# A change to a kernel

A Trainium2 kernel in raw Bass. Each change is traced through the code before it is run; then its result is given, and at the end why.

## The inputs

From the reference program:

~~~python
D_MODEL = 1024
BATCH = 1
SEQ = 256
DEPTH = 1
SC_WIDTH = D_MODEL
CONV_K = 3
GMLP_WIDTH = D_MODEL
GMLP_GROUPS = 8
GMLP_GROUP_DIM = GMLP_WIDTH // GMLP_GROUPS
CHUNK = 128
N_EXPERTS = 32
TOP_K = 4
D_FF = D_MODEL
SWIGLU_LIMIT = 7.0
SWIGLU_ALPHA = 1.702
MOE_BLOCK = 256
NORM_EPS = 1e-6
D_IN = 3 * SC_WIDTH + 2 * GMLP_WIDTH + 2 * D_MODEL
kernel_name = "hybrid_conv_gmlp_moe_adaln_trunk"
_drawn_inputs = setup_inputs
def setup_inputs(seed: int = 0) -> dict:
    key = jax.random.key(seed)
    ks = jax.random.split(key, 19)
    def nrm(k, shape, std):
        return jax.random.normal(k, shape, jnp.float32) * std
    return {
        "x": nrm(ks[0], (BATCH, SEQ, D_MODEL), 1.0),
        "c": nrm(ks[1], (BATCH, D_MODEL), 1.0),
        "w_ada": nrm(ks[2], (DEPTH, D_MODEL, 6 * D_MODEL), 0.5 * D_MODEL ** -0.5),
        "b_ada": nrm(ks[3], (DEPTH, 6 * D_MODEL), 0.1),
        "norm_mix_g": 1.0 + nrm(ks[4], (DEPTH, D_MODEL), 0.05),
        "w_in": nrm(ks[5], (DEPTH, D_MODEL, D_IN), D_MODEL ** -0.5),
        "conv_w": nrm(ks[6], (DEPTH, CONV_K, SC_WIDTH), CONV_K ** -0.5),
        "w_spatial": nrm(ks[7], (DEPTH, GMLP_GROUPS, CHUNK, CHUNK), CHUNK ** -0.5),
        "b_spatial": 1.0 + nrm(ks[8], (DEPTH, GMLP_GROUPS, CHUNK), 0.1),
        "ln_v_g": 1.0 + nrm(ks[9], (DEPTH, GMLP_WIDTH), 0.05),
        "w_out": nrm(ks[10], (DEPTH, D_MODEL, D_MODEL), D_MODEL ** -0.5),
        "norm_ffn_g": 1.0 + nrm(ks[11], (DEPTH, D_MODEL), 0.05),
        "router_w": nrm(ks[12], (DEPTH, D_MODEL, N_EXPERTS), D_MODEL ** -0.5),
        "router_b": nrm(ks[13], (DEPTH, N_EXPERTS), 0.01),
        "w_gate_up": nrm(ks[14], (DEPTH, N_EXPERTS, D_MODEL, 2 * D_FF), D_MODEL ** -0.5),
        "b_gate_up": nrm(ks[15], (DEPTH, N_EXPERTS, 2 * D_FF), 0.02),
        "w_down": nrm(ks[16], (DEPTH, N_EXPERTS, D_FF, D_MODEL), D_FF ** -0.5),
        "b_down": nrm(ks[17], (DEPTH, N_EXPERTS, D_MODEL), 0.02),
        "final_norm_g": 1.0 + nrm(ks[18], (D_MODEL,), 0.05),
    }
def setup_inputs(seed=0):
    import zlib
    import numpy as np
    out = dict(_drawn_inputs(seed))
    spreads = {}
    factors = {'b_spatial': 3.601, 'ln_v_g': 6.097, 'router_b': 11.754, 'b_gate_up': 8.0, 'b_down': 8.0}
    for name, (base, spread) in spreads.items():
        noise = np.random.default_rng([zlib.crc32(name.encode()), seed]).standard_normal(out[name].shape)
        drawn = base * np.exp(spread * noise) if base else spread * noise
        out[name] = __import__('jax').numpy.asarray(drawn.astype(out[name].dtype))
    for name, factor in factors.items():
        out[name] = (out[name] * factor).astype(out[name].dtype)
    return out
~~~

## The kernel

This version passes the check below. Parts that the changes do not touch are left out, as marked.

~~~python
import concourse.bass as bass
from concourse import mybir
from contextlib import ExitStack
def hybrid_trunk(nc, x_in, c_in, w_ada, b_ada, norm_mix_g, w_in, conv_w, w_spatial, b_spatial, ln_v_g,
                 w_out, norm_ffn_g, router_w, router_b, w_gate_up, b_gate_up, w_down, b_down,
                 final_norm_g, out):
    f32r = mybir.dt.float32r
    f32, i32, u32, bf16 = mybir.dt.float32, mybir.dt.int32, mybir.dt.uint32, mybir.dt.bfloat16
    ALU, ACT, AX = mybir.AluOpType, mybir.ActivationFunctionType, mybir.AxisListType
    ds = bass.ds
    P = 128
    DEPTH, D, D_IN = w_in.shape
    T = x_in.shape[1]
    E = router_w.shape[2]
    FF = w_down.shape[2]
    NG = w_spatial.shape[1]
    TOP_K = 4
    LIMIT, ALPHA, EPS = 7.0, 1.702, 1e-6
    TA = T // P
    KT = D // P
    HALF = 512
    NH = D // HALF
    CAP = 32
    MAXR = T // CAP
    NQ = P // CAP
    QC = D // NQ
    KQ = QC // P
    ALL_ROUNDS = T * TOP_K // CAP + E
# ... lines 29 to 55 left out
    with ctx:
        def sb(name, shape, dt=f32):
            return ctx.enter_context(nc.sbuf_tensor(name, shape, dt))
        def sem(name):
            return ctx.enter_context(nc.semaphore(name))
# ... lines 61 to 79 left out
        HV = sb("HV", [P, TA, D])
        mod = sb("mod", [P, 3, HALF])
        EW = sb("EW", [P, 3 * HALF])
        b_gu = sb("b_gu", [P, HALF])
        ident = sb("ident", [P, P])
        iota = sb("iota", [P, CAP])
        pos = sb("pos", [P, TA, E])
        wts = sb("wts", [P, TA, E])
        cols = sb("cols", [P, 7 * KT])
        stat = sb("stat", [P, 64])
# ... lines 90 to 111 left out
        hf = tmp[:, D:3 * D].rearrange("p (k t) -> p k t", t=T)
        rows = EW[0:7 * KT, HALF:HALF + P]
        row_sum = stat[:, 58:59]
        gffn = EW[0:64, 2 * HALF:3 * HALF]
        gffn_all = EW[:, 2 * HALF:3 * HALF]
        gate = [sig, stmp]
        b_dn = EW[:, 0:HALF]
        part = EW[:, 2 * HALF:2 * HALF + T]
        wT = EW[:, 2 * HALF + T:2 * HALF + 2 * T]
        onehot = mod[:, 0, 0:8 * E].rearrange("p (n e) -> p n e", e=E)
        logits = mod[:, 0, 8 * E:10 * E].rearrange("p (a e) -> p a e", a=TA)
        mask = mod[:, 0, 10 * E:11 * E].bitcast(bf16).rearrange("p (a e) -> p a e", a=TA)
        top = mod[:, 0, 12 * E:12 * E + 16].rearrange("p (a j) -> p a j", a=TA)
        topi = mod[:, 0, 12 * E + 16:12 * E + 32].bitcast(u32).rearrange("p (a j) -> p a j", a=TA)
        topf = mod[:, 0, 12 * E + 32:12 * E + 48].rearrange("p (a j) -> p a j", a=TA)
        topw = mod[:, 0, 12 * E + 48:12 * E + 56].rearrange("p (a j) -> p a j", a=TA)
        negm = mod[:, 0, 12 * E + 56:12 * E + 58]
        esum = mod[:, 0, 12 * E + 58:12 * E + 60]
# ... lines 130 to 136 stand in the diff
        key, key_turned, ahead, rank_row, hit_id, hit_more = [order_row(i) for i in range(6)]
        id_row, more_row, unit_row, upto, passed, hit_round, round_row = [order_row(6 + i) for i in range(7)]
        rank_col, id_col, more_col, owner, expert_col, place_rank = [stat[:, 51 + i:52 + i] for i in range(6)]
        rounds = mod[0:1, 1, 0:6 * E + 1].bitcast(i32)
        pcol = stat[:, 50:51]
        n_rounds = rounds[:, 0:E]
        freed = rounds[:, E:2 * E]
        total = rounds[:, 2 * E:2 * E + 1]
        expert_of = rounds[:, 3 * E:3 * E + ALL_ROUNDS + 1]
        expert_at = rounds[:, 5 * E + 1:6 * E + 1]
        UNITS = 6
        PLACE = ("spare", 2, 0, 8, 9, 1, 3, 4, 5, 6, 7, "trio")
        TURN = 2
        TURNS = (E - 2) // TURN
        USES = TURN * UNITS // SLOTS
        assert TURNS * TURN + 2 == E and USES * SLOTS == TURN * UNITS and SLOTS == EARLY + 2 == len(PLACE)
# ... lines 153 to 161 left out
        def down_row(u, k):
            return unit_pair(u)[:, k // KQ, (k % KQ) * D:(k % KQ + 1) * D]
        def paired(v):
            return v.rearrange("p (c q) -> p q c", q=KQ)
        def halves(v):
            return v.rearrange("p (q c) -> p q c", q=KQ)
        work = trio[:, 1, :]
        S = work[:, 0:256].rearrange("p (a s) -> p a s", a=TA)
        Sw = work[:, 256:512].rearrange("p (a s) -> p a s", a=TA)
        gfq = work[:, 640:640 + QC]
        sel = work[:, 896:896 + P].rearrange("p (j s) -> p j s", j=4)
        hg = work[:, 1024:1024 + QC]
        hTg = work[:, 1280:1280 + QC].rearrange("p (q s) -> p q s", q=KQ)
        actT = work[:, 1536:1536 + QC].rearrange("p (q s) -> p q s", q=KQ)
# ... lines 176 to 182 stand in the diff
        GU, Ub, Db, Xb = B[4], B[5], B[6], B[7]
        G = GU[:, 0:QC]
        ranks = B[4][:, 0:3 * E]
        s_x = sem("s_x"); s_rows = sem("s_rows"); s_bada_rest = sem("s_bada_rest"); s_first = [sem(f"s_first{c}") for c in range(PARTS)]; s_aside = [sem(f"s_aside{r}") for r in range(2)]; s_gffn = sem("s_gffn")
        s_ws = sem("s_ws"); s_bs = sem("s_bs"); s_lng = sem("s_lng"); s_rw = sem("s_rw")
        s_bgu = sem("s_bgu"); s_bdn = sem("s_bdn"); s_gfin = sem("s_gfin"); s_out = sem("s_out")
# ... lines 189 to 192 left out
        dve_step = sem("dve_step")
# ... lines 194 to 206 left out
        hh_ready = sem("hh_ready"); hl_ready = sem("hl_ready")
        mix_done = sem("mix_done"); gm_sb = sem("gm_sb")
        x2_ready = sem("x2_ready"); xs_ready = sem("xs_ready"); x2_sq = sem("x2_sq"); x2_var = sem("x2_var"); x2_std = sem("x2_std")
        fs_row = sem("fs_row"); fs_done = sem("fs_done"); fh_done = sem("fh_done")
        fhT_done = sem("fhT_done"); fhT_ready = sem("fhT_ready"); shl_done = sem("shl_done"); shl_ready = sem("shl_ready"); h2_ready = sem("h2_ready"); h2T_done = sem("h2T_done"); h2T_act = sem("h2T_act"); h2T_dve = sem("h2T_dve")
# ... lines 212 to 218 stand in the diff
        gathered = sem("gathered"); hg_ready = sem("hg_ready"); hTg_done = sem("hTg_done")
        hTg_ready = sem("hTg_ready"); gu_done = sem("gu_done"); gmin_ready = sem("gmin_ready")
        sig_ready = sem("sig_ready"); gs_ready = sem("gs_ready"); swT_done = sem("swT_done")
        swT_ready = sem("swT_ready"); clip_done = sem("clip_done")
        act_ready = sem("act_ready"); actT_done = sem("actT_done"); actT_ready = sem("actT_ready")
        down_done = sem("down_done"); released = sem("released")
        y_all = sem("y_all"); x3_sq = sem("x3_sq"); x3_var = sem("x3_var"); x3_std = sem("x3_std"); o_ready = sem("o_ready"); xg_ready = sem("xg_ready"); oa_ready = sem("oa_ready"); rst_ready = sem("rst_ready")
# ... lines 226 to 229 left out
        gu_v = w_gate_up[0].rearrange("e (g p q) n -> e g p (q n)", p=P, q=KQ)
        dn_v = w_down[0].rearrange("e (h g p q) n -> e h p g (q n)", h=2, p=P, q=KQ)
        bgu_v = b_gate_up[0].rearrange("e (s g c) -> g e s c", s=2, g=NQ)
        SS, VAR, STD, RST = 0, 4, 6, 8
        VS, NMU, VSS, VVAR, VSTD, VRST = 10, 14, 16, 18, 20, 22
        SS2, VAR2, STD2, RST2 = 24, 30, 32, 34
        SS3, VAR3, STD3, RST3 = 36, 42, 44, 46
        WARM = 49
        EPS_AT = 48
# ... lines 239 to 276 left out
        def _(sp):
            sp.dma_start(x_sb[:, :, :], x_in[0].rearrange("(a p) n -> p a n", p=P)).then_inc(s_x, 16)
            for n, (kind, s, h) in enumerate(units):
# ... lines 280 to 310 left out
                if n == split_units[3]:
                    for j in range(4):
                        sp.dma_start(mod[32 * j:32 * j + 32, 1:3, :], ba[j][1:3].partition_broadcast(32)).then_inc(s_bada_rest, 16)
                if n == split_units[5]:
# ... lines 315 to 322 left out
                    for i in range(TA * NH):
                        h_dn = i % NH
                        sp.dma_start(b_dn[E * i:E * i + E, :], b_down[0][:, h_dn * HALF:(h_dn + 1) * HALF]).then_inc(s_bdn, 16)
            def load(u, e):
# ... lines 327 to 329 left out
                else:
                    sp.dma_start(unit_pair(u), dn_v[e, j - NQ]).then_inc(s_unit[u % SLOTS], 16)
# ... lines 332 to 350 left out
            load(10, 1)
            sp.wait_ge(x_added, 1)
            load(11, 1)
            def freed_before(q):
# ... lines 355 to 369 stand in the diff
            before, e = next_expert(E - 1 - TURN, UNITS, last=True)
            u = UNITS * E - 1
            sp.wait_ge(released, before + UNITS)
            for g, s_half in enumerate((s_unit[u % SLOTS], s_last)):
                sp.dma_start(unit_pair(u)[:, g, :], dn_v[e, 1, :, g, :]).then_inc(s_half, 16)
# ... lines 375 to 384 stand in the diff
            done = [0]
            def one(ins, signal):
                ins.then_inc(pool_step, 1)
                done[0] += 1
                pool.wait_ge(pool_step, done[0])
                if signal is not None:
                    pool.nop().then_inc(signal, 1)
            G_ = nc.gpsimd
            one(G_.memset(ident[:, :], 0.0), None)
            one(G_.affine_select(out=ident[:, :], in_=ident[:, :], compare_op=ALU.not_equal, fill=1.0,
                                 base=0, pattern=[[-1, P]], channel_multiplier=1), c_ident)
            one(G_.iota(iota[:, :], pattern=[[1, CAP]], base=0, channel_multiplier=0,
                        allow_small_or_imprecise_dtypes=True), c_iota)
            one(G_.iota(pcol, pattern=[[1, 1]], base=0, channel_multiplier=1,
                        allow_small_or_imprecise_dtypes=True), c_pcol)
            one(G_.memset(stat[:, EPS_AT:EPS_AT + 1], EPS), c_eps)
            pool.wait_ge(s_ws, 16)
            one(G_.affine_select(out=ws_nat, in_=ws_nat, compare_op=ALU.is_ge, fill=0.0,
                                 base=0, pattern=[[0, NG], [-1, P]], channel_multiplier=1), ws_masked)
            one(G_.memset(below, 1.0), None)
            one(G_.affine_select(out=below, in_=below, compare_op=ALU.is_gt, fill=0.0,
                                 base=0, pattern=[[1, P]], channel_multiplier=-1), None)
            one(G_.memset(ones, 1.0), None)
            one(G_.memset(stack, 0.0), None)
            for j in range(4):
                v = stack[32 * j:32 * j + 32, :]
                one(G_.affine_select(out=v, in_=v, compare_op=ALU.not_equal, fill=1.0,
                                     base=0, pattern=[[-1, E]], channel_multiplier=1), c_late if j == 3 else None)
            pool.wait_ge(lg_done, 1)
            one(G_.memset(yw, 0.0), y_zero)
            one(G_.memset(SwT, 0.0), y_zero)
            one(G_.iota(handicap, pattern=[[-1, E]], base=0, channel_multiplier=0,
                        allow_small_or_imprecise_dtypes=True), None)
            for q in range(FIXED):
                one(G_.memset(handicap[:, q:q + 1], float(E * E * (FIXED - q))), None)
            one(G_.iota(rank_at[:, 0:FIXED], pattern=[[1, FIXED]], base=0, channel_multiplier=0,
# ... lines 421 to 429 stand in the diff
        def _(act):
            A = nc.scalar.activation
            act.dma_start(rows[4 * KT:5 * KT, :], c_in[0].rearrange("(k p) -> k p", p=P)).then_inc(s_rows, 16)
            act.dma_start(rows[0:KT, :], norm_mix_g[0].rearrange("(k p) -> k p", p=P)).then_inc(s_rows, 16)
            act.dma_start(rows[KT:4 * KT, :], conv_w[0].rearrange("j (k p) -> (j k) p", p=P)).then_inc(s_rows, 16)
            act.dma_start(rows[5 * KT:7 * KT, :], b_ada[0][0:2 * D].rearrange("(k p) -> k p", p=P)).then_inc(s_rows, 16)
            act.wait_ge(cols_ready, 1)
            A(cT, cols[:, 4 * KT:5 * KT], ACT.Silu).then_inc(silu_done, 1)
            act.wait_ge(s_x, 16)
            for a in range(TA):
                A(junk[a], x_sb[:, a, :], ACT.Square, accum_out=stat[:, SS + a:SS + a + 1]).then_inc(x_sq, 1)
            act.wait_ge(x_var, 1)
            A(stat[:, STD:STD + TA], stat[:, VAR:VAR + TA], ACT.Sqrt).then_inc(x_std, 1)
            def split_high(j, cs=None):
                n = split_units[j]
                src = raw_slot(n).rearrange("p (k n) -> p k n", k=KT)
                for c in range(pieces[j]) if cs is None else cs:
# ... lines 447 to 452 left out
                    A(part_of(wh[j % 2], c, j), part_of(src, c, j), ACT.Copy).then_inc(split_h, 1)
            for side in range(PARTS):
# ... lines 455 to 458 left out
                for k in (k0 + 2, k0 + 3):
                    A(hf[:, k, :], B[k // 2][:, T * (k % 2):T * (k % 2) + T], ACT.Identity,
                      scale=scm[:, k:k + 1], bias=shm[:, k:k + 1]).then_inc(hT_act, 1)
                act.wait_ge(hT_dve, 2 * side + 2)
                A(two_of(hh, 2 * side), two_of(hf, 2 * side), ACT.Copy).then_inc(hh_ready, 1)
                act.wait_ge(hT_act, 2 * side + 2)
                A(two_of(hh, 2 * side + 1), two_of(hf, 2 * side + 1), ACT.Copy).then_inc(hh_ready, 1)
                split_high(side, range(1, V_PIECES))
            split_high(2)
            for h in range(NH):
                for a in range(TA):
                    act.wait_ge(v_done, NH * h + a + 1)
                    A(HV[:, a, h * HALF:(h + 1) * HALF], B[4 + 2 * h + a][:, :], ACT.Gelu,
                      accum_out=stat[:, VS + 2 * a + h:VS + 2 * a + h + 1]).then_inc(v_gelu, 1)
            split_high(3)
            act.wait_ge(v_mu, 1)
            for a in range(TA):
                A(junk[a], HV[:, a, :], ACT.Square, bias=stat[:, NMU + a:NMU + a + 1],
                  accum_out=stat[:, VSS + a:VSS + a + 1]).then_inc(v_sq, 1)
            act.wait_ge(v_var, 1)
            A(stat[:, VSTD:VSTD + TA], stat[:, VVAR:VVAR + TA], ACT.Sqrt).then_inc(v_std, 1)
            def m_high(h, b):
                act.wait_ge(m_sum, 2 * h + b + 1)
                A(mh[:, 4 * h + 2 * b:4 * h + 2 * b + 2, :], accB[:, 2 * b:2 * b + 2, :], ACT.Copy).then_inc(mh_ready, 1)
            for h in range(NH):
                for n, s in enumerate(SECTIONS):
                    for b in range(2):
# ... lines 486 to 494 left out
                        if s == SC_C:
                            if h > 0:
                                act.wait_ge(m_sum, 2 * (h - 1) + b + 1)
                            A(accA[:, 2 * b:2 * b + 2, :], bank.rearrange("p (t n) -> p t n", n=T), ACT.Copy).then_inc(sec_act, 1)
                        elif s == U_:
                            if h > 0:
                                act.wait_ge(m_sum, 2 * (h - 1) + b + 1)
                            A(accC[:, 2 * b:2 * b + 2, :], bank.rearrange("p (t n) -> p t n", n=T), ACT.Gelu).then_inc(sec_act, 1)
                        else:
# ... lines 504 to 509 left out
                            A(sig, bank, ACT.Sigmoid).then_inc(sec_act, 1)
# ... lines 511 to 513 left out
            for h in range(NH):
                for q in range(4):
                    A(gate[h][32 * q:32 * q + 32, :], mod[32 * h:32 * h + 32, 1, :], ACT.Copy).then_inc(gm_sb, 1)
            A(stat[:, WARM:WARM + 1], stat[:, VVAR:VVAR + 1], ACT.Sqrt).then_inc(act_step, 1)
            for n in range(TA * NH):
                act.wait_ge(x2_ready, n + 1)
                a, h = n % TA, n // TA
                A(gffn_all, x_sb[:, a, h * HALF:(h + 1) * HALF], ACT.Square,
                  accum_out=stat[:, SS2 + 2 * a + h:SS2 + 2 * a + h + 1]).then_inc(x2_sq, 1)
                act.wait_ge(x2_sq, n + 1)
                if n == TA - 1:
                    for a2 in range(TA):
                        act.wait_ge(h2T_done, a2 + 1)
                        A(hT[:, 0:QW, a2 * P:(a2 + 1) * P], B[a2][:, :].rearrange("p (k t) -> p k t", t=P), ACT.Copy).then_inc(h2T_act, 1)
            act.wait_ge(x2_var, 1)
            A(stat[:, STD2:STD2 + TA], stat[:, VAR2:VAR2 + TA], ACT.Sqrt).then_inc(x2_std, 1)
            act.wait_ge(h2T_done, 4)
            A(hT[:, QW:KT, P:T], B[3][:, :].rearrange("p (k t) -> p k t", t=P), ACT.Copy).then_inc(h2T_act, 1)
            act.wait_ge(part_done, 1)
            A(part, B[6][:, 0:T], ACT.Copy).then_inc(part_ready, 1)
            act.wait_ge(top_ready, 1)
            for a in range(TA):
                A(topw[:, a, :], top[:, a, 0:TOP_K], ACT.Exp, bias=negm[:, a:a + 1],
                  accum_out=esum[:, a:a + 1]).then_inc(exp_done, 1)
            act.wait_ge(gathered, 1)
            A(halves(hg), paired(Db[:, 0:QC]), ACT.Copy).then_inc(hg_ready, 1)
            act.wait_ge(wT_done, 1)
            A(wT, B[7][:, 0:T], ACT.Copy).then_inc(wT_ready, 1)
            def one_round(n):
                act.wait_ge(gmin_ready, n + 1)
                A(sg, gs, ACT.Sigmoid, scale=ALPHA).then_inc(sig_ready, 1)
                act.wait_ge(gathered, n + 2)
                A(halves(hg), paired(Db[:, 0:QC]), ACT.Copy).then_inc(hg_ready, 1)
                act.wait_ge(actT_done, n + 1)
                A(actT, Xb[:, 0:QC].rearrange("p (q s) -> p q s", q=KQ), ACT.Copy).then_inc(actT_ready, 1)
                act.wait_ge(swT_done, n + 1)
                A(SwT, Ub[:, 0:T], ACT.Copy).then_inc(swT_ready, 1)
            act.wait_ge(table_ready, 2)
            n_all = act.value_load(total, min_val=E, max_val=ALL_ROUNDS)
# ... lines 553 to 577 stand in the diff
            steps = [0]
            def step(ins):
                steps[0] += 1
                ins.then_inc(dve_step, 1)
                dve.wait_ge(dve_step, steps[0])
# ... lines 583 to 585 left out
            step(V.scalar_tensor_tensor(cols[:, 6 * KT:7 * KT], cols[:, 6 * KT:7 * KT], 1.0, cols[:, 0:KT], ALU.add, ALU.mult))
            dve.wait_ge(c_ident, 1)
            V.tensor_reduce(row_sum, ident[:, 0:P:32], AX.X, ALU.add).then_inc(sums_ready, 1)
            dve.wait_ge(silu_done, 1)
            V.tensor_copy(cond, cT.unsqueeze(2).broadcast_to([P, KT, 32])).then_inc(cond_ready, 1)
            dve.wait_ge(x_sq, TA)
            V.tensor_scalar(stat[:, VAR:VAR + TA], stat[:, SS:SS + TA], 1.0 / D, EPS, ALU.mult, ALU.add).then_inc(x_var, 1)
            dve.wait_ge(x_std, 1)
            step(V.reciprocal(stat[:, RST:RST + TA], stat[:, STD:STD + TA]))
            for a in range(TA):
                V.tensor_scalar(HV[:, a, :], x_sb[:, a, :], stat[:, RST + a:RST + a + 1], None, ALU.mult).then_inc(xn_ready, 1)
            def add_bias(i):
# ... lines 598 to 600 left out
                V.tensor_tensor(mod[:, i, :], B[7][:, :], mod[:, i, :], ALU.add).then_inc(mod_ready, 1)
# ... lines 602 to 606 left out
            for side in range(PARTS):
                k0 = side * KT // PARTS
                ks = slice(k0, k0 + KT // PARTS)
                for g in range(2):
# ... lines 611 to 613 left out
                    V.tensor_copy(mod[:, g, :], first_bank(side, g)[:, :]).then_inc(part_row, 1)
# ... lines 615 to 623 left out
                V.tensor_tensor(scm[:, ks], scm[:, ks], cols[:, 6 * KT + k0:6 * KT + k0 + QW], ALU.add).then_inc(scale_ready, 1)
                dve.wait_ge(scale_ready, side + 1)
                dve.wait_ge(xnT_done, 1)
                for k in (k0, k0 + 1):
                    V.tensor_scalar(hf[:, k, :], B[k // 2][:, T * (k % 2):T * (k % 2) + T],
                                    scm[:, k:k + 1], shm[:, k:k + 1], ALU.mult, ALU.add).then_inc(hT_dve, 1)
# ... lines 630 to 634 left out
            def weigh(i, q):
# ... lines 636 to 644 left out
                V.scalar_tensor_tensor(weighed[:, :, :], w[:, 1], cT[:, 2 * q + 1:2 * q + 2], weighed[:, :, :], ALU.mult, ALU.add).then_inc(ada_used, 1)
                dve.wait_ge(ada_used, 4 * i + q + 1)
                if q == 3:
                    dve.nop().then_inc(weighed_ready, 1)
# ... lines 649 to 653 left out
            V.tensor_scalar(stat[:, NMU:NMU + TA], stat[:, NMU:NMU + TA], -1.0 / D, None, ALU.mult).then_inc(v_mu, 1)
            dve.wait_ge(v_sq, TA)
            V.tensor_scalar(stat[:, VVAR:VVAR + TA], stat[:, VSS:VSS + TA], 1.0 / D, EPS, ALU.mult, ALU.add).then_inc(v_var, 1)
# ... lines 657 to 659 left out
            for a in range(TA):
                step(V.tensor_scalar(HV[:, a, :], HV[:, a, :], stat[:, NMU + a:NMU + a + 1],
                                     stat[:, VRST + a:VRST + a + 1], ALU.add, ALU.mult))
                V.tensor_tensor(HV[:, a, :], HV[:, a, :], lng, ALU.mult).then_inc(v_ready, 1)
# ... lines 664 to 670 left out
            for h in range(NH):
                for n, s in enumerate(SECTIONS):
                    for b in range(2):
# ... lines 674 to 704 left out
                        elif s == U_:
                            c = 2 * h + b
                            dve.wait_ge(sp_done, c + 1)
                            bias = bs_all[:, 4 * h + 2 * b:4 * h + 2 * b + 2, :].unsqueeze(2).broadcast_to([P, 2, TA, P])
                            V.tensor_tensor(stmp.rearrange("p (t a n) -> p t a n", t=2, a=TA),
                                            B[6][:, :].rearrange("p (t a n) -> p t a n", t=2, a=TA), bias, ALU.add).then_inc(sp_used, 1)
# ... lines 711 to 713 left out
                        elif s == GATE_B:
# ... lines 715 to 717 left out
                            V.tensor_tensor(accB[:, two, :], accB[:, two, :], accC[:, two, :], ALU.add).then_inc(m_sum, 1)
# ... lines 719 to 731 left out
            V.scalar_tensor_tensor(mod[0:64, 2, :], mod[0:64, 2, :], 1.0, gffn, ALU.add, ALU.mult).then_inc(fs_row, 1)
            dve.wait_ge(fs_row, 1)
            for g in range(NQ):
                V.tensor_copy(gfq[CAP * g:CAP * g + CAP, :], mod[64 + 32 * (g // 2):96 + 32 * (g // 2), 2, (g % 2) * QC:(g % 2) * QC + QC]).then_inc(gf_used, 1)
# ... lines 736 to 738 left out
            V.tensor_tensor(b_dn[2 * E:4 * E, :], b_dn[2 * E:4 * E, :], mod[2 * E:4 * E, 2, :], ALU.mult).then_inc(gf_used, 1)
            for n in range(TA * NH):
                a, h = n % TA, n // TA
                cs = slice(h * HALF, (h + 1) * HALF)
# ... lines 743 to 745 left out
                V.tensor_tensor(x_sb[:, a, cs], x_sb[:, a, cs], HV[:, a, cs], ALU.add).then_inc(x2_ready, 1)
                dve.wait_ge(x2_ready, n + 1)
                dve.wait_ge(fs_done, h + 1)
                V.tensor_tensor(HV[:, a, cs], x_sb[:, a, cs], B[6 + h][:, :], ALU.mult).then_inc(xs_ready, 1)
            dve.wait_ge(x2_sq, TA * NH)
            step(V.tensor_tensor(stat[:, VAR2:VAR2 + TA], stat[:, SS2:SS2 + 4:2], stat[:, SS2 + 1:SS2 + 4:2], ALU.add))
            V.tensor_scalar(stat[:, VAR2:VAR2 + TA], stat[:, VAR2:VAR2 + TA], 1.0 / D, EPS, ALU.mult, ALU.add).then_inc(x2_var, 1)
# ... lines 753 to 756 left out
            def h_norm(h, a):
                cs = slice(h * HALF, (h + 1) * HALF)
                dve.wait_ge(fh_done, h + 1)
                V.scalar_tensor_tensor(HV[:, a, cs], HV[:, a, cs], stat[:, RST2 + a:RST2 + a + 1], B[4 + h][:, :], ALU.mult, ALU.add).then_inc(h2_ready, 1)
# ... lines 761 to 764 left out
            V.tensor_tensor(shl, B[0][:, 0:E], rb, ALU.add).then_inc(shl_ready, 1)
# ... lines 766 to 776 left out
            oh = onehot.rearrange("p (a j) e -> p a j e", a=TA)
            for a in range(TA):
                step(V.tensor_tensor(oh[:, a], iota[:, 0:E].unsqueeze(1).broadcast_to([P, TOP_K, E]),
                                     topf[:, a, 0:TOP_K].unsqueeze(2).broadcast_to([P, TOP_K, E]), ALU.is_equal))
            for a in range(TA):
                V.tensor_reduce(mask[:, a, :], oh[:, a].rearrange("p j e -> p e j"), AX.X, ALU.max).then_inc(mask_ready, 1)
            h_norm(1, 1)
            dve.wait_ge(exp_done, TA)
            dve.wait_ge(mask_ready, TA)
            step(V.reciprocal(esum, esum))
# ... lines 787 to 792 stand in the diff
            def select(e):
                for a in range(TA):
                    V.tensor_scalar(S[:, a, :].rearrange("p (g s) -> p g s", g=NQ), iota[:, :].unsqueeze(1).broadcast_to([P, NQ, CAP]),
                                    pos[:, a, ds(e, 1)], None, ALU.is_equal).then_inc(s_ready, 1)
            def select_weighted(e):
                for a in range(TA):
                    V.tensor_scalar(Sw[:, a, :].rearrange("p (g s) -> p g s", g=NQ), iota[:, :].unsqueeze(1).broadcast_to([P, NQ, CAP]),
                                    pos[:, a, ds(e, 1)], wts[:, a, ds(e, 1)], ALU.is_equal, ALU.mult).then_inc(sw_ready, 1)
            def select_bias(e):
                V.tensor_copy(sel, ident[:, :].rearrange("p (g e) -> p g e", g=NQ)[:, :, ds(e, 1)].broadcast_to([P, NQ, CAP])).then_inc(sel_ready, 1)
# ... lines 803 to 822 stand in the diff
            step(V.tensor_scalar(ahead, key, key_turned[:, 0:1], 0.0, ALU.is_gt, ALU.add, accum_out=rank_col))
            step(V.transpose(key_turned, rank_at))
            step(V.transpose(rank_row, rank_col.broadcast_to([P, E])))
            step(V.scalar_tensor_tensor(hit_more, rank_row, key_turned[:, 0:1], nover, ALU.is_equal, ALU.mult, accum_out=more_col))
            step(V.scalar_tensor_tensor(hit_id, rank_row, key_turned[:, 0:1], iota[:, 0:E], ALU.is_equal, ALU.mult, accum_out=id_col))
# ... lines 828 to 836 stand in the diff
            step(V.tensor_scalar(passed, upto, pcol[:, 0:1], 0.0, ALU.is_le, ALU.add, accum_out=owner))
            step(V.scalar_tensor_tensor(hit_round, iota[:, 0:E], owner, id_row, ALU.is_equal, ALU.mult, accum_out=expert_col))
            step(V.transpose(round_row, expert_col.broadcast_to([P, E])))
            for n in range(0, ALL_ROUNDS + 1, E):
                k = min(E, ALL_ROUNDS + 1 - n)
                V.tensor_copy(expert_of[:, n:n + k], round_row[n:n + 1, 0:k]).then_inc(list_ready, 1)
            dve.wait_ge(list_ready, 3)
            def one_round(n):
                e = dve.value_load(expert_of[0:1, ds(n + 1, 1)], min_val=0, max_val=E - 1)
                dve.wait_ge(gathered, n + 1)
                dve.wait_ge(pos_moved, n + 1)
                select(e)
                dve.wait_ge(gu_done, n + 1)
                V.tensor_scalar(halves(gs), paired(GU[:, 0:QC]), LIMIT, None, ALU.min).then_inc(gmin_ready, 1)
                V.tensor_scalar(halves(ua), paired(GU[:, QC:2 * QC]), LIMIT, -LIMIT, ALU.min, ALU.max).then_inc(clip_done, 1)
                dve.wait_ge(sig_ready, n + 1)
                V.tensor_tensor(gs, gs, sg, ALU.mult).then_inc(gs_ready, 1)
                dve.wait_ge(gs_ready, n + 1)
                dve.wait_ge(clip_done, n + 1)
                V.scalar_tensor_tensor(ua, ua, 1.0, gs, ALU.add, ALU.mult).then_inc(act_ready, 1)
                dve.wait_ge(hTg_done, n + 2)
                V.tensor_copy(hTg, G[:, 0:QC].rearrange("p (q s) -> p q s", q=KQ)).then_inc(hTg_ready, 1)
                dve.wait_ge(swT_done, n + 1)
                select_weighted(e)
                select_bias(e)
                dve.wait_ge(sw_ready, TA * n + 2 * TA)
                V.tensor_scalar(pos[:, :, ds(e, 1)], pos[:, :, ds(e, 1)], -float(CAP), None, ALU.add).then_inc(pos_moved, 1)
                dve.wait_ge(down_done, n + 1)
                V.tensor_tensor(yw, Db[:, 0:QC], gfq, ALU.mult).then_inc(yw_ready, 1)
            dve.wait_ge(table_ready, 2)
            n_all = dve.value_load(total, min_val=E, max_val=ALL_ROUNDS)
# ... lines 868 to 884 stand in the diff
            WARM_LOAD, WARM_SPLIT, WARM_RANK = 24, 24, 16
            TR = nc.tensor.transpose
            def arrived(n):
                pe.wait_ge(*landed(n))
# ... lines 889 to 892 left out
            def product(o, k, left, right):
                for n, (i, j) in enumerate(((0, 0), (0, 1), (1, 0))):
# ... lines 895 to 898 left out
            TR(B[6][:, 0:7 * KT], rows, ident[0:7 * KT, 0:7 * KT]).then_inc(rowsT_done, 1)
# ... lines 900 to 980 left out
            for h in range(NH):
                for i, s in enumerate(SECTIONS):
                    j = NH + NS * h + i
                    for b in range(2):
# ... lines 985 to 996 left out
                        for tt in range(2):
                            for k in range(KT):
                                split_ready(j, k)
                                cs = slice(P * (2 * b + tt), P * (2 * b + tt) + P)
# ... lines 1001 to 1009 left out
            def spread(dst, i, j, signal):
                rows_ = slice(32 * j, 32 * j + 32)
                M(dst[:, :], ident[rows_, 32 * j:32 * j + 1].broadcast_to([32, P]), mod[rows_, i, :], start=True, stop=True).then_inc(signal, 1)
# ... lines 1013 to 1077 left out
            t.then_inc(x_added, 1)
# ... lines 1079 to 1085 left out
            def gather():
                for a in range(TA):
                    for g in range(NQ):
                        t = M(Db[CAP * g:CAP * g + CAP, 0:QC], S[:, a, CAP * g:CAP * g + CAP], HV[:, a, g * QC:(g + 1) * QC],
                              start=(a == 0), stop=(a == TA - 1))
                t.then_inc(gathered, 1)
            def turn(dst, src, signal):
                for q in range(KQ):
                    t = TR(dst[:, P * q:P * q + P], src[:, P * q:P * q + P], ident[:, :])
                t.then_inc(signal, 1)
# ... lines 1096 to 1118 stand in the diff
            pe.reg_mov(rnd, 0)
            def stream(dst, src, rows_of, u0, turns, first, split=False):
                per = KQ if rows_of is gate_up_row else 2 * KQ
                for k in range(KT):
                    u = u0 + k // per
                    if k % per == 0:
                        pe.wait_ge(s_unit[u % SLOTS], 16 * (USES * turns + unit_uses(u)))
                    if split and k == KT - KQ:
                        pe.wait_ge(s_last, 16)
                    for g in range(NQ):
                        w = rows_of(u, k % per)
                        o = dst[CAP * g:CAP * g + CAP, :]
                        if rows_of is gate_up_row:
                            w = w[:, :, g * QC:(g + 1) * QC]
# ... lines 1133 to 1140 left out
            def bias():
                for g in range(NQ):
                    M(GU[CAP * g:CAP * g + CAP, :], sel[:, g, :], b_gu[:, :], start=True, stop=False)
            def scatter(n, last=False):
                for q in range(2):
                    pe.wait_ge(spread_out, 2 * NQ * n + NQ * (q + 1))
                    for a in range(TA):
                        for h in range(NH):
                            g = 2 * h + (q + a) % 2
                            rows_ = slice(CAP * g, CAP * g + CAP)
                            M(Yb[a][h][:, (g % 2) * QC:(g % 2) * QC + QC], SwT[rows_, a * P:(a + 1) * P], yw[rows_, :],
                              start=False, stop=True, skip_group_check=True).then_inc(y_all if last and q == 1 else spread_out, 1)
# ... lines 1153 to 1155 left out
            def one_round(r, turns, split):
                n = pe.snap(rnd, min_val=0, max_val=ALL_ROUNDS)
                u0 = UNITS * r
                pe.wait_ge(sel_ready, n + 1)
                pe.wait_ge(hTg_ready, n + 1)
                bias()
                stream(GU, hTg, gate_up_row, u0, turns, False).then_inc(gu_done, 1)
# ... lines 1163 to 1166 left out
                pe.nop().then_inc(released, 1)
# ... lines 1168 to 1171 left out
                pe.wait_ge(hg_ready, n + 2)
# ... lines 1173 to 1175 left out
                for a in range(TA):
                    t = TR(Ub[:, a * P:(a + 1) * P], Sw[:, a, :], ident[:, :])
                t.then_inc(swT_done, 1)
                pe.wait_ge(actT_ready, n + 1)
                stream(Db[:, 0:QC], actT, down_row, u0 + NQ, turns, True, split).then_inc(down_done, 1)
                pe.wait_ge(down_done, n + 1)
                pe.nop().then_inc(released, 1)
                pe.reg_add(rnd, rnd, 1)
            def expert(e, r, turns, split=False):
                more = pe.value_load(n_rounds[0:1, ds(e, 1)], min_val=1, max_val=MAXR)
                with pe.Fori(0, more):
                    one_round(r, turns, split)
            with nc.Fori(0, TURNS, engines=[pe.engine], hint_back_edge=True) as i:
                for r in range(TURN):
# ... lines 1190 to 1195 stand in the diff
            pe.wait_ge(hTg_ready, n + 1)
            wait_outputs(n)
            scatter(n, last=True)
_INS = ["x", "c", "w_ada", "b_ada", "norm_mix_g", "w_in", "conv_w", "w_spatial", "b_spatial", "ln_v_g",
        "w_out", "norm_ffn_g", "router_w", "router_b", "w_gate_up", "b_gate_up", "w_down", "b_down",
# ... lines 1201 to 1217 left out
~~~

## The check

Each version is built for the chip and then run in the instruction-level simulator with its race detector on. The run must end, and the outputs must be finite and agree with the reference within bounds. A version can fail by a data race, a semaphore race, a deadlock, NaN or inf, wrong values, a read of memory that it has not written, or a refusal by the build. The simulator fills memory that was never written with NaN and refuses most reads of bytes that still belong to an earlier tile.

## Change 1, to the kernel above

~~~diff
--- before.py
+++ after.py
@@ -130,7 +130,7 @@
         shl = mod[:, 0, 12 * E + 64:13 * E + 64]
         over = mod[:, 0, 0:E * (MAXR - 1)].rearrange("p (e m) -> p e m", e=E)
         nover = mod[:, 0, E * (MAXR - 1):E * MAXR]
-        FIXED = 2
+        FIXED = 5
         def order_row(i):
             return mod[:, 0, E * i:E * i + E] if i < 7 else mod[:, 0, E * (i + 1):E * (i + 2)]
         handicap, rank_at = mod[:, 1, 7 * E:8 * E], mod[:, 1, 8 * E:9 * E]
@@ -176,7 +176,7 @@
         wts4 = work[:, 1536:1536 + TA * P].rearrange("p (a n) -> p a n", a=TA)
         SwT = work[:, 1792:1792 + T]
         yw = EW[:, HALF + QC:HALF + 2 * QC]
-        gs, sg, ua = EW[:, 0:QC], EW[:, HALF:HALF + QC], EW[:, 2 * HALF:2 * HALF + QC]
+        gs, sg, ua = mod[:, 2, 0:QC], EW[:, HALF:HALF + QC], EW[:, 2 * HALF:2 * HALF + QC]
         gfin = unit_pair(UNITS * (E - 2) + 2)[:, 0, 0:D]
         B = [ctx.enter_context(nc.psum_tensor(f"B{n}", [P, HALF], f32)) for n in range(8)]
         Yb = [B[0:NH], B[NH:2 * NH]]
@@ -212,7 +212,7 @@
         part_done = sem("part_done"); part_ready = sem("part_ready"); lg_done = sem("lg_done")
         top_ready = sem("top_ready"); exp_done = sem("exp_done"); mask_ready = sem("mask_ready")
         wts_ready = sem("wts_ready"); rank_done = sem("rank_done"); wT_done = sem("wT_done")
-        wT_ready = sem("wT_ready"); table_ready = sem("table_ready"); order_ready = sem("order_ready"); list_ready = sem("list_ready"); c_order = sem("c_order"); x_added = sem("x_added"); y_zero = sem("y_zero"); pos_moved = sem("pos_moved"); over_ready = sem("over_ready")
+        wT_ready = sem("wT_ready"); table_ready = sem("table_ready"); order_ready = sem("order_ready"); first_freed = sem("first_freed"); opened = sem("opened"); list_ready = sem("list_ready"); c_order = sem("c_order"); x_added = sem("x_added"); y_zero = sem("y_zero"); pos_moved = sem("pos_moved"); over_ready = sem("over_ready")
         yw_ready = sem("yw_ready"); spread_out = sem("spread_out"); c_eps = sem("c_eps"); gf_used = sem("gf_used")
         s_unit = [sem(f"s_unit{n}") for n in range(SLOTS)]; s_last = sem("s_last")
         s_ready = sem("s_ready"); sw_ready = sem("sw_ready"); sel_ready = sem("sel_ready")
@@ -355,15 +355,20 @@
                 return sp.value_load(freed[0:1, ds(q, 1)], min_val=0, max_val=UNITS * ALL_ROUNDS)
             def expert_in(q):
                 return sp.value_load(expert_at[0:1, ds(q, 1)], min_val=0, max_val=E - 1)
-            def next_expert(q, u0, last=False):
+            def next_expert(q, u0, last=False, e=None):
                 before = freed_before(q)
-                e = expert_in(q + TURN)
+                if e is None:
+                    e = expert_in(q + TURN)
                 for j in range(UNITS - 1 if last else UNITS):
                     sp.wait_ge(released, before + (j + 1))
                     load(u0 + j, e)
                 return before, e
+            assert FIXED >= 2 * TURN
+            sp.wait_ge(first_freed, 1)
+            for q in range(TURN):
+                next_expert(q, UNITS * q, e=q + TURN)
             sp.wait_ge(order_ready, 2)
-            with sp.Fori(0, TURNS - 1) as i:
+            with sp.Fori(1, TURNS - 1) as i:
                 for r in range(TURN):
                     next_expert(TURN * i + r, UNITS * r)
             next_expert(E - 2 - TURN, 0)
@@ -375,10 +380,10 @@
             before = freed_before(E - 2)
             sp.wait_ge(released, before + 3)
             sp.dma_start(gfin, final_norm_g[:].partition_broadcast(P)).then_inc(s_gfin, 16)
-            for h in range(NH):
-                cs = slice(h * HALF, (h + 1) * HALF)
-                sp.wait_ge(o_ready, h + 1)
-                sp.dma_start(out[0, P:2 * P, cs], HV[:, 1, cs]).then_inc(s_out, 16)
+            for n in range(TA * NH - 1):
+                a, cs = n // NH, slice(n % NH * HALF, (n % NH + 1) * HALF)
+                sp.wait_ge(o_ready, n + 1)
+                sp.dma_start(out[0, a * P:(a + 1) * P, cs], HV[:, a, cs]).then_inc(s_out, 16)
             sp.wait_ge(s_out, 16 * TA * NH)
         @block.gpsimd
         def _(pool):
@@ -421,9 +426,11 @@
                         allow_small_or_imprecise_dtypes=True), None)
             thirds = rank_at[:, FIXED:E].rearrange("p (g t) -> p t g", t=3)
             few = (E - FIXED) // 3
-            for t, (step, base) in enumerate(((1, FIXED), (-1, E - 1), (1, FIXED + few))):
-                one(G_.iota(thirds[:, t, :], pattern=[[step, few]], base=base, channel_multiplier=0,
-                            allow_small_or_imprecise_dtypes=True), c_order if t == 2 else None)
+            MILD = 2
+            for to, n, step, base in ((thirds[:, 0, 0:MILD], MILD, 1, FIXED + few - MILD), (thirds[:, 0, MILD:few], few - MILD, 1, FIXED),
+                                      (thirds[:, 1, :], few, -1, E - 1), (thirds[:, 2, :], few, 1, FIXED + few)):
+                one(G_.iota(to, pattern=[[step, n]], base=base, channel_multiplier=0,
+                            allow_small_or_imprecise_dtypes=True), c_order if base == FIXED + few else None)
             pool.nop().then_inc(yw_ready, 1)
             pool.nop().then_inc(swT_ready, 1)
         @block.scalar
@@ -553,25 +560,28 @@
             with nc.Fori(0, n_all, engines=[act.engine], hint_back_edge=True) as n:
                 one_round(n)
             A(stat[:, WARM:WARM + 1], stat[:, VVAR:VVAR + 1], ACT.Sqrt).then_inc(act_step, 1)
-            act.wait_ge(y_all, TA * NH)
-            squares = [EW[:, HALF * n:HALF * n + HALF] for n in range(3)] + [HV[:, 1, 0:HALF]]
-            for n in range(TA * NH):
-                a, h = n // NH, n % NH
-                A(squares[n], Yb[a][h][:, :], ACT.Square,
-                  accum_out=stat[:, SS3 + 2 * a + h:SS3 + 2 * a + h + 1]).then_inc(x3_sq, 1)
+            squares = [EW[:, 0:HALF], mod[:, 2, :], EW[:, 2 * HALF:3 * HALF], HV[:, 0, HALF:2 * HALF]]
+            def square(n):
+                act.wait_ge(y_all, n + 1)
+                if n == TA * NH - 1:
+                    act.wait_ge(xg_ready, 1)
+                A(squares[n], Yb[n // NH][n % NH][:, :], ACT.Square,
+                  accum_out=stat[:, SS3 + n:SS3 + n + 1]).then_inc(x3_sq, 1)
+            def deviation(a):
+                act.wait_ge(x3_var, a + 1)
+                A(stat[:, STD3 + a:STD3 + a + 1], stat[:, VAR3 + a:VAR3 + a + 1], ACT.Sqrt, scale=1.0 / D,
+                  bias=stat[:, EPS_AT:EPS_AT + 1]).then_inc(x3_std, 1)
             act.wait_ge(c_eps, 1)
-            act.wait_ge(x3_var, 1)
-            A(stat[:, STD3:STD3 + TA], stat[:, VAR3:VAR3 + TA], ACT.Sqrt, scale=1.0 / D,
-              bias=stat[:, EPS_AT:EPS_AT + 1]).then_inc(x3_std, 1)
-            act.wait_ge(rst_ready, 1)
-            for h in range(NH):
-                cs = slice(h * HALF, (h + 1) * HALF)
-                act.wait_ge(xg_ready, h + 1)
-                A(HV[:, 0, cs], HV[:, 0, cs], ACT.Copy, scale=stat[:, RST3:RST3 + 1]).then_inc(oa_ready, 1)
-            for h in range(NH):
-                cs = slice(h * HALF, (h + 1) * HALF)
-                act.wait_ge(oa_ready, h + 1)
-                act.dma_start(out[0, 0:P, cs], HV[:, 0, cs]).then_inc(s_out, 16)
+            for n in range(3):
+                square(n)
+            deviation(0)
+            square(3)
+            deviation(1)
+            act.wait_ge(rst_ready, 2)
+            cs = slice(HALF, 2 * HALF)
+            A(HV[:, 1, cs], HV[:, 1, cs], ACT.Copy, scale=stat[:, RST3 + 1:RST3 + 2]).then_inc(oa_ready, 1)
+            act.wait_ge(oa_ready, 1)
+            act.dma_start(out[0, P:2 * P, cs], HV[:, 1, cs]).then_inc(s_out, 16)
         @block.vector
         def _(dve):
             V = nc.vector
@@ -787,6 +797,7 @@
             step(V.tensor_tensor(topw, topw, esum.unsqueeze(2).broadcast_to([P, TA, TOP_K]), ALU.mult))
             for a in range(TA):
                 step(V.tensor_tensor(oh[:, a], oh[:, a], topw[:, a, :].unsqueeze(2).broadcast_to([P, TOP_K, E]), ALU.mult))
+            step(V.memset(unit_row, 1.0))
             dve.wait_ge(rank_done, 1)
             step(V.scalar_tensor_tensor(pos[:, :, :], ranks[:, 0:TA * E].rearrange("p (a e) -> p a e", a=TA), 1.0, mask, ALU.add, ALU.mult))
             step(V.tensor_scalar(pos[:, :, :], pos[:, :, :], -1.0, None, ALU.add))
@@ -803,20 +814,22 @@
             dve.wait_ge(c_iota, 1)
             dve.wait_ge(c_ident, 1)
             select(0)
-            for a in range(TA):
-                V.tensor_reduce(wts[:, a, :], oh[:, a].rearrange("p j e -> p e j"), AX.X, ALU.add).then_inc(wts_ready, 1)
-            dve.wait_ge(wts_ready, TA)
-            V.tensor_copy(wts4.rearrange("p a (r e) -> p a r e", e=E), wts[:, :, :].unsqueeze(2).broadcast_to([P, TA, P // E, E])).then_inc(wts_ready, 1)
             step(V.scalar_tensor_tensor(over, ranks[:, TA * E:TA * E + E].unsqueeze(2).broadcast_to([P, E, MAXR - 1]), 1.0 / CAP,
                                         iota[:, 1:MAXR].unsqueeze(1).broadcast_to([P, E, MAXR - 1]), ALU.mult, ALU.is_gt))
             step(V.tensor_reduce(nover, over, AX.X, ALU.add))
             V.tensor_scalar(n_rounds[:, 0:FIXED], nover[0:1, 0:FIXED], 1.0, None, ALU.add).then_inc(table_ready, 1)
+            step(V.tensor_tensor_scan(upto[:, 0:FIXED], unit_row[:, 0:FIXED], nover[:, 0:FIXED], 0.0, ALU.add, ALU.add))
+            V.tensor_scalar(freed[:, 0:FIXED], upto[0:1, 0:FIXED], float(UNITS), -float(UNITS), ALU.mult, ALU.add).then_inc(first_freed, 1)
+            select_bias(0)
+            dve.wait_ge(hTg_done, 1)
+            V.tensor_copy(hTg, G[:, 0:QC].rearrange("p (q s) -> p q s", q=KQ)).then_inc(hTg_ready, 1)
+            for a in range(TA):
+                V.tensor_reduce(wts[:, a, :], oh[:, a].rearrange("p j e -> p e j"), AX.X, ALU.add).then_inc(wts_ready, 1)
+            dve.wait_ge(wts_ready, TA)
+            V.tensor_copy(wts4.rearrange("p a (r e) -> p a r e", e=E), wts[:, :, :].unsqueeze(2).broadcast_to([P, TA, P // E, E])).then_inc(wts_ready, 1)
             select_weighted(0)
-            select_bias(0)
             dve.wait_ge(sw_ready, TA)
             V.tensor_scalar(pos[:, :, 0:1], pos[:, :, 0:1], -float(CAP), None, ALU.add).then_inc(pos_moved, 1)
-            dve.wait_ge(hTg_done, 1)
-            V.tensor_copy(hTg, G[:, 0:QC].rearrange("p (q s) -> p q s", q=KQ)).then_inc(hTg_ready, 1)
             dve.wait_ge(c_order, 1)
             step(V.scalar_tensor_tensor(key, nover, float(E), handicap, ALU.mult, ALU.add))
             step(V.transpose(key_turned, key))
@@ -828,9 +841,8 @@
             step(V.transpose(more_row, more_col.broadcast_to([P, E])))
             step(V.transpose(id_row, id_col.broadcast_to([P, E])))
             V.tensor_copy(expert_at, id_row[0:1, :]).then_inc(order_ready, 1)
-            step(V.memset(unit_row, 1.0))
             step(V.tensor_tensor_scan(upto, unit_row, more_row, 0.0, ALU.add, ALU.add))
-            V.tensor_scalar(freed, upto[0:1, :], float(UNITS), -float(UNITS), ALU.mult, ALU.add).then_inc(order_ready, 1)
+            V.tensor_scalar(freed[:, FIXED:E], upto[0:1, FIXED:E], float(UNITS), -float(UNITS), ALU.mult, ALU.add).then_inc(order_ready, 1)
             V.tensor_scalar(n_rounds[:, FIXED:E], more_row[0:1, FIXED:E], 1.0, None, ALU.add).then_inc(order_ready, 1)
             V.tensor_copy(total, upto[0:1, E - 1:E]).then_inc(table_ready, 1)
             dve.wait_ge(c_pcol, 1)
@@ -868,17 +880,26 @@
             with nc.Fori(0, n_all, engines=[dve.engine], hint_back_edge=True) as n:
                 one_round(n)
             dve.wait_ge(s_gfin, 16)
-            for h in range(NH):
-                dve.wait_ge(x3_sq, h + 1)
-                V.tensor_tensor(HV[:, 0, h * HALF:(h + 1) * HALF], Yb[0][h][:, :], gfin[:, h * HALF:(h + 1) * HALF], ALU.mult).then_inc(xg_ready, 1)
-            dve.wait_ge(x3_sq, TA * NH)
-            V.tensor_tensor(stat[:, VAR3:VAR3 + TA], stat[:, SS3:SS3 + 4:2], stat[:, SS3 + 1:SS3 + 4:2], ALU.add).then_inc(x3_var, 1)
-            dve.wait_ge(x3_std, 1)
-            V.reciprocal(stat[:, RST3:RST3 + TA], stat[:, STD3:STD3 + TA]).then_inc(rst_ready, 1)
-            dve.wait_ge(rst_ready, 1)
-            for h in range(NH):
-                cs = slice(h * HALF, (h + 1) * HALF)
-                V.scalar_tensor_tensor(HV[:, 1, cs], Yb[1][h][:, :], stat[:, RST3 + 1:RST3 + 2], gfin[:, cs], ALU.mult, ALU.mult).then_inc(o_ready, 1)
+            halves_of = [slice(h * HALF, (h + 1) * HALF) for h in range(NH)]
+            dve.wait_ge(y_all, TA * NH)
+            V.tensor_tensor(HV[:, 1, halves_of[1]], Yb[1][1][:, :], gfin[:, halves_of[1]], ALU.mult).then_inc(xg_ready, 1)
+            def variance(a):
+                dve.wait_ge(x3_sq, NH * (a + 1))
+                V.tensor_tensor(stat[:, VAR3 + a:VAR3 + a + 1], stat[:, SS3 + 2 * a:SS3 + 2 * a + 1], stat[:, SS3 + 2 * a + 1:SS3 + 2 * a + 2], ALU.add).then_inc(x3_var, 1)
+            def inverse(a):
+                dve.wait_ge(x3_std, a + 1)
+                V.reciprocal(stat[:, RST3 + a:RST3 + a + 1], stat[:, STD3 + a:STD3 + a + 1]).then_inc(rst_ready, 1)
+                dve.wait_ge(rst_ready, a + 1)
+            def output(a, h):
+                cs = halves_of[h]
+                V.scalar_tensor_tensor(HV[:, a, cs], Yb[a][h][:, :], stat[:, RST3 + a:RST3 + a + 1], gfin[:, cs], ALU.mult, ALU.mult).then_inc(o_ready, 1)
+            variance(0)
+            inverse(0)
+            output(0, 0)
+            variance(1)
+            output(0, 1)
+            inverse(1)
+            output(1, 0)
         @block.tensor
         def _(pe):
             M = nc.tensor.matmul
@@ -1096,23 +1117,21 @@
             def open_sum(a, h):
                 rows_ = slice(E * (NH * a + h), E * (NH * a + h) + E)
                 M(Yb[a][h][:, :], wT[rows_, a * P:(a + 1) * P], b_dn[rows_, :],
-                  start=False, stop=True, skip_group_check=True).then_inc(spread_out, 1)
+                  start=False, stop=True, skip_group_check=True).then_inc(opened, 1)
             keep_warm(WARM_RANK, B[7])
             pe.wait_ge(s_ready, TA)
             pe.wait_ge(h2_ready, TA * NH)
             gather()
+            pe.wait_ge(hg_ready, 1)
+            turn(G, hg, hTg_done)
             pe.wait_ge(wts_ready, TA + 1)
             for a in range(TA):
                 t = TR(B[7][:, a * P:(a + 1) * P], wts4[:, a, :], ident[:, :])
             t.then_inc(wT_done, 1)
-            pe.wait_ge(hg_ready, 1)
+            pe.wait_ge(x_added, 1)
+            for _ in range(NQ):
+                pe.nop().then_inc(spread_out, 1)
             pe.wait_ge(table_ready, 1)
-            turn(G, hg, hTg_done)
-            pe.wait_ge(wT_ready, 1)
-            pe.wait_ge(gf_used, NQ + 1)
-            for a in range(TA):
-                for h in range(NH):
-                    open_sum(a, h)
             pe.wait_ge(y_zero, 2)
             pe.wait_ge(s_bgu, 16 * NQ)
             rnd = pe.alloc_register("pe_round")
@@ -1190,6 +1209,14 @@
                     expert(TURN * i + r, r, i)
                 pe.wait_ge(order_ready, 3)
             expert(E - 2, 0, TURNS)
+            n = pe.snap(rnd, min_val=1, max_val=ALL_ROUNDS)
+            pe.wait_ge(spread_out, 2 * NQ * n + NQ)
+            pe.wait_ge(wT_ready, 1)
+            pe.wait_ge(gf_used, NQ + 1)
+            for a in range(TA):
+                for h in range(NH):
+                    open_sum(a, h)
+            pe.wait_ge(opened, NH * TA)
             expert(E - 1, 1, TURNS, split=True)
             n = pe.snap(rnd, min_val=0, max_val=ALL_ROUNDS)
             pe.wait_ge(swT_ready, n + 1)
~~~

### Trace

1. The diff, in order.
- `FIXED` goes from 2 to 5. It sizes `handicap`, `rank_at`, `thirds`, `n_rounds[:, 0:FIXED]`.
- `gs` moves from `EW[:, 0:QC]` to `mod[:, 2, 0:QC]`.
- New semaphores `first_freed` and `opened`.
- SP: the first `TURN` prefetches run ahead of `order_ready`; the loop starts at 1. Its output DMAs cover three blocks.
- Pool: `thirds` is filled by four iotas.
- ACT tail: new squares, `deviation`, one scaled block and one DMA.
- DVE: `unit_row` memset moves up; `over`/`nover`, `first_freed`, `select_bias(0)` and the `hTg` copy move ahead of the `wts` reductions; `freed` is split; new tail.
- PE: `turn(G, hg, hTg_done)` moves ahead of the `wts4` transposes and of `pe.wait_ge(table_ready, 1)`; `open_sum` moves behind `expert(E - 2, ...)`; four nops increment `spread_out`.

2. Pool ranks. E=32, so `few` = 27/3 = 9. The iotas write 12..13, 5..11, 31..23 and 14..22: every rank 5..31 once, with widths 2, 7, 9, 9. `c_order` is signalled where base == 14, which only the last has. The largest handicap is 1024*5 = 5120, exact in fp32. Nothing wrong here.

3. `gs` and `EW`. QC=256. `b_dn` is EW 0:512, `sg` 512:768, `yw` 768:1024, `ua` 1024:1280, `wT` 1280:1536. Since `open_sum` now reads `b_dn` and `wT` late, neither may be overwritten by a round; with `gs` in `mod[:, 2]` none of `sg`, `yw`, `ua` touches them. Printed `mod[:, 2]` readers such as the `gfq` copies and the `b_dn` multiply are earlier on DVE. Closed.

4. SP. `first_freed` follows `freed[:, 0:5] = 6*upto - 6`; SP reads entries 0 and 1 and loads experts 2 and 3, both fixed since FIXED=5 >= 4. Trip i=1 reads `freed` 2 and 3 and `expert_at` 4 and 5 after `order_ready` 2, whose two increments are `expert_at` and `freed[:, 5:32]`. Counts agree.

5. `spread_out`. Four nops give 4, as the four `open_sum` increments did. `scatter(0)` waits for 4 and 8. With n rounds run and one scatter of eight increments per round (the call itself stands in left-out lines), the total is 8n+4, which is the new wait before `open_sum`. The nops follow `pe.wait_ge(x_added, 1)`, so they do not stand for an unfinished matmul. `opened` reaches 4 = NH*TA. No hang shows here.

6. `wT_ready` no longer precedes the rounds. Can PE overwrite B[7] before ACT copies `wT` out? ACT issues that copy before round 0's `sg`; the Trainium skill's PSUM page gives ScalarE a strict FIFO queue, and `act_ready` follows `sig_ready`. The transposing lines into `Xb` are left out, so this is set aside.

7. PE's early `turn`. It writes `G = GU[:, 0:QC]`, that is B[4] columns 0:256. `ranks = B[4][:, 0:3 * E]` is columns 0:96 of that same bank. Who still reads `ranks`? DVE reads columns 0:64 for `pos`, then runs `select(0)`, then
`step(V.scalar_tensor_tensor(over, ranks[:, TA * E:TA * E + E]...` over columns 64:96. PE's chain is: `s_ready` >= 2 (from `select(0)`), `h2_ready` >= 4 (the printed `h_norm(1, 1)` comes earlier on DVE), `gather()`, ACT's `hg` copy after `gathered`, `hg_ready` >= 1, `turn`. No member of that chain lies after the `over` read. Before the change `pe.wait_ge(table_ready, 1)` stood ahead of `turn`, and `table_ready` is incremented after `nover`, so the read was ordered. Now that wait stands after `turn`. `turn` itself, printed in full, contains no wait. The read of B[4] 64:96 by DVE and the write of B[4] 0:256 by PE are unordered. By the skill's PSUM page two engines on one bank and quadrant also collide, whatever the columns.

8. Would time hide it? DVE issues `over` directly after `select(0)`, while PE has eight matmuls and an ACT copy first, so in practice the read may finish earlier. That is timing, not an ordering; no semaphore expresses it, and a happens-before detector sees the pair.

9. The moved `wts` reductions. They read `oh`, a view of `onehot = mod[:, 0, 0:8 * E]`, columns 0:256. `over` is `mod[:, 0, 0:E * (MAXR - 1)]`, MAXR=8, so columns 0:224, and `nover` is 224:256. Formerly `wts` was reduced before `over` was written. Now DVE writes `over` and `nover` first, each with `step`, then reduces `oh`. All eight weighted one-hot rows are already replaced by 0/1 overflow flags and overflow counts. So `wts`, `wts4`, `Sw` and `wT` are finite but wrong, on every schedule: a second, independent fault.

10. Other DVE moves. `unit_row` is `order_row(8)` = columns 288:320, the spent logits; `upto` is columns 320:352, over `mask`, and is written after `pos` used the mask. `hTg` at work 1280:1536 and `sel` at 896:1024 miss S, Sw and `wts4` (1536:1792). These close.

11. Tail. `square(0)` to `square(2)` read B[0], B[1], B[2] after `y_all` 1, 2, 3; DVE reads B[3] after `y_all` 4, and `square(3)` waits for `xg_ready`. `squares[3]` is HV[:, 0, 512:1024], overwritten by `output(0, 1)` only after `variance(1)` waits for `x3_sq` 4. `o_ready` order (0,0), (0,1), (1,0) matches SP's n = 0, 1, 2; with ACT's block `s_out` reaches 64. ACT's copy waits for `rst_ready` 2. No fault.

12. Weighing. Two faults stand. The lost `onehot` spoils the expert weights on every schedule, but shows only when outputs are compared. The B[4] pair in step 7 is unordered by any semaphore and is met during the run, when the first `turn` executes under the race detector. The forecast is a data race first; wrong values would be the result if the detector let that pair by.

Verdict before the run: it fails with a data race (chance of passing: 3 in 100).

### Result

The version failed with a data race.

~~~text
PsumBankConflict: PSUM bank conflict (core 0): PE WRITE(B4) and the earlier DVE READ(B4) both use PSUM bank 4, partitions 0-31, and nothing orders them: the earlier instruction is DVE instruction #199 and engine PE is only synchronized with DVE instructions through #198.
Prior Instruction I-1327 : DVE TensorScalarPtr out=[dt.float32@mod_set:[[1536, 128], [1, 224]]] in=[dt.float32@B4_set+64:[[512, 128], [1, 32], [0, 7]], 0.03125, dt.float32@iota_set+1:[[32, 128], [0, 32], [1, 7]]] op0=AluOpType.mult reverse0=False op1=AluOpType.is_gt reverse1=False apply_transpose=False is_tensor_scalar_addr=False is_scalar_tensor_tensor=True is_tensor_tensor_scan=False negate_second_output=False  update:S[dve_step]++1
Current Instruction I-3239 :  PE Matmult wait:S[hg_ready]>=1 out=[dt.float32@B4_set:[[512, 128], [1, 128]]] in=[dt.float32@ident_set:[[128, 128], [1, 128]], dt.float32@trio_set+3072:[[6144, 128], [1, 128]]] start_tensor_calc=True stop_tensor_calc=True is_transpose=True tile_size=(128, 128) tile_position=(0, 0) 
~~~

## Trying a fix

Step 7: I-3239 is the first transpose of `turn`, writing B4; I-1327, DVE #199, is the `over` read, one past #198. PE needs `table_ready` before `turn`. Step 9's overwrite of `oh` remains behind it, so the `wts` reductions must precede `over`.

~~~diff
--- before.py
+++ after.py
@@ -815,4 +815,7 @@
             dve.wait_ge(c_ident, 1)
             select(0)
+            for a in range(TA):
+                V.tensor_reduce(wts[:, a, :], oh[:, a].rearrange("p j e -> p e j"), AX.X, ALU.add).then_inc(wts_ready, 1)
+            dve.wait_ge(wts_ready, TA)
             step(V.scalar_tensor_tensor(over, ranks[:, TA * E:TA * E + E].unsqueeze(2).broadcast_to([P, E, MAXR - 1]), 1.0 / CAP,
                                         iota[:, 1:MAXR].unsqueeze(1).broadcast_to([P, E, MAXR - 1]), ALU.mult, ALU.is_gt))
@@ -824,7 +827,4 @@
             dve.wait_ge(hTg_done, 1)
             V.tensor_copy(hTg, G[:, 0:QC].rearrange("p (q s) -> p q s", q=KQ)).then_inc(hTg_ready, 1)
-            for a in range(TA):
-                V.tensor_reduce(wts[:, a, :], oh[:, a].rearrange("p j e -> p e j"), AX.X, ALU.add).then_inc(wts_ready, 1)
-            dve.wait_ge(wts_ready, TA)
             V.tensor_copy(wts4.rearrange("p a (r e) -> p a r e", e=E), wts[:, :, :].unsqueeze(2).broadcast_to([P, TA, P // E, E])).then_inc(wts_ready, 1)
             select_weighted(0)
@@ -1124,4 +1124,5 @@
             gather()
             pe.wait_ge(hg_ready, 1)
+            pe.wait_ge(table_ready, 1)
             turn(G, hg, hTg_done)
             pe.wait_ge(wts_ready, TA + 1)
@@ -1132,5 +1133,4 @@
             for _ in range(NQ):
                 pe.nop().then_inc(spread_out, 1)
-            pe.wait_ge(table_ready, 1)
             pe.wait_ge(y_zero, 2)
             pe.wait_ge(s_bgu, 16 * NQ)
~~~

`table_ready` rises after the `over` read and before DVE waits for `hTg_done`, so the moved wait orders B4 without a cycle. The reductions now read `oh` intact, and `wts_ready` still reaches 3. No storage is added. The remaining risk is a further conflict, most likely around the late `open_sum` or the reuse of B[7], where left-out lines decide; the printed counts close, so a pass is likely. Chance of passing: 82 in 100.

The patched version passed the check.

The pass confirms that the two moves together cure the race and give finite outputs that agree with the reference. Neither was run alone, so the effect of moving the reductions is shown by the code only; nothing was run on a chip. The wait also covers `nover` and `n_rounds`, slightly more than the read needs. Given up: `turn` again waits for `table_ready`, and `first_freed` and the `hTg` copy stand behind the two `wts` reductions. Kept: `turn` stays ahead of the `wts4` transposes, and the `hTg` copy ahead of the `wts4` copy.

## Why change 1 failed

The rule comes from the code, the message and the Trainium skill's PSUM page: two engines on one bank and quadrant need an order, whichever columns they touch. Before the change, `pe.wait_ge(table_ready, 1)` ahead of `turn` gave it, because that increment follows the stepped `over` and `nover`. The page says an overlap on a chip raises `PSUM_COLLISION` and mostly gives the reader wrong data; whether the timing overlaps there was not run.

The second rule comes from the views of `mod[:, 0]`: the last read of `oh` has to precede the first write of `over` or `nover` on the same columns. The old order of the reductions protected it.

The trace in hindsight. Step 7 decided the run, and its lost wait holds. Recounted: `few` 9, ranks 5..31 each once, `over` 32*7 = 224 columns, `spread_out` 8n+4, `s_out` 64. The message's output pattern agrees with the address of `over` in step 9; the wrong values there were not run, since the race came first, and the patched version removes both causes at once. Steps 5 and 6 rested on left-out lines; the pass of the patched version shows no fault there, without showing those lines. Step 1 is wrong that `FIXED` sizes `handicap` and `rank_at`: both stay E columns wide, and `FIXED` sets how many of their first columns belong to the fixed experts.

To carry over. When a PSUM access moves ahead of a semaphore wait, list every pending access of another engine to that bank and quadrant, by any name, and check that the remaining waits still order each of them. When a read moves behind a write, compare the column ranges of the views sharing the buffer.
